# A change to a kernel

A Trainium2 kernel in raw Bass. Each change is traced through the code before it is run; then its result is given, and at the end why.

## The inputs

From the reference program:

~~~python
D_MODEL = 1024
BATCH = 1
SEQ = 512
DEPTH = 1
ROPE_THETA = 500000.0
EPS = 1e-6
Q_BLOCK = 128
A_HEADS = 8
A_KV_HEADS = 2
A_HEAD_DIM = 64
A_ROT_DIM = A_HEAD_DIM // 4
IDX_HEADS = 8
IDX_DIM = 64
IDX_ROT_DIM = IDX_DIM // 4
INDEX_TOPK_MAX = 256
B_HEADS = 8
B_Q_RANK = 256
B_KV_RANK = 128
B_NOPE_DIM = 64
B_ROPE_DIM = 32
B_V_DIM = 64
D_FF = 2816
CONV_WIDTH = 3
A_Q_W = A_HEADS * A_HEAD_DIM
A_KV_W = A_KV_HEADS * A_HEAD_DIM
IDX_Q_W = IDX_HEADS * IDX_DIM
B_OUT_W = B_HEADS * B_V_DIM
IN_SPLITS = [A_Q_W, A_KV_W, A_KV_W, IDX_Q_W, IDX_DIM, IDX_HEADS,
             B_Q_RANK, B_KV_RANK, B_ROPE_DIM, D_MODEL, D_MODEL]
IN_PROJ_W = int(sum(IN_SPLITS))
IN_OFFSETS = [int(o) for o in np.cumsum(IN_SPLITS)[:-1]]
N_META = 16
GRID_W = 64
HEAD_DIM = 64
BLOCK = 128
A_HEADS_2 = 4
NA_ROWS_MAX = 8
NA_COLS = 16
C_HEADS = 8
C_KV_HEADS = 2
WINDOW = 128
T5_BUCKETS = 32
T5_MAX_DIST = 128
N_BRANCH = 3
BRANCH_W = 512
A_COLS = 3 * A_HEADS_2 * 2 * HEAD_DIM
NEG = -1e30
def setup_inputs(seed=0):
    out = dict(first_inputs(seed))
    for name, value in second_inputs(seed + 1).items():
        if name != "x":
            out[name + "_2"] = value
    return out
def setup_inputs(seed=0):
    import zlib
    import numpy as np
    out = dict(_drawn_inputs(seed))
    spreads = {}
    factors = {'norm_mix_g': 3.638,
     'idx_k_norm_g': 4.987,
     'q_a_norm_g': 8.0,
     'kv_a_norm_g': 8.0,
     'norm_ffn_g': 3.201,
     'conv_b': 5.322,
     'lambda_q2_2': 4.402,
     'lambda_k2_2': 8.0,
     'subln_gain_2': 2.935,
     'sink_logits_2': 8.0,
     'norm_ffn2_2': 3.074}
    for name, (base, spread) in spreads.items():
        noise = np.random.default_rng([zlib.crc32(name.encode()), seed]).standard_normal(out[name].shape)
        drawn = base * np.exp(spread * noise) if base else spread * noise
        out[name] = __import__('jax').numpy.asarray(drawn.astype(out[name].dtype))
    for name, factor in factors.items():
        out[name] = (out[name] * factor).astype(out[name].dtype)
    return out
~~~

## The kernel

This version passes the check below. Parts that the changes do not touch are left out, as marked.

~~~python
from contextlib import ExitStack
import math
import numpy as np
import concourse.bass as bass
from concourse import mybir
P = 128
D = 1024
SEQ = 512
META = 16
T = META + SEQ
KT = D // P
D_FF = 2816
F_TILES = D_FF // P
HALF = F_TILES // 2
# ... lines 15 to 17 left out
NEG = -1e30
# ... lines 19 to 36 left out
GAIN = {}
# ... lines 38 to 55 left out
    def turn(period, rot, rows, first=0):
# ... lines 57 to 70 left out
PHASES = [("setup",),
# ... lines 72 to 77 left out
NORMS = {"norm_mix_2": (KT, P, True)}
def items(n0, n1):
    e = {}
    for s, k in ((0, n0), (1, n1)):
        e.update({f"raw_in{s}": 32 * k, f"hi_ready{s}": 2 * k, f"split{s}": 2 * k, f"item_done{s}": k, f"acc_free{s}": k})
# ... lines 83 to 88 stand in the diff
    return phase[0] == "proj_out" or (phase[0] == "down" and phase[2] == 1)
def norm_events(count, split):
    e = {"table_in": 1, "sq_used": 1, "root_ready": 1, "rstd_ready": 1}
# ... lines 92 to 99 left out
def share_tiles(items, numbers, places, apart=()):
    tiles = [(n, k) for n in numbers for k in range(items[n][3])]
    at, out = 0, []
    for j in range(places):
        end, mine = (j + 1) * len(tiles) // places, []
# ... lines 105 to 120 left out
    def dense(n, first=0, end=None):
# ... lines 122 to 223 left out
    at = order.index(("rope", items.index(("aq", "A1", 3, KT))))
# ... lines 225 to 227 left out
FRONT_TURNED = {e: x for x, e in enumerate(e for e in FRONT_ORDER if e[0] in ("turn", "vturn", "oturn"))}
# ... lines 229 to 242 left out
BRANCHES = ("A2", "B2", "C2")
TURNS = [(name, i) for name in BRANCHES for i in range(4)]
# ... lines 245 to 306 left out
    for turn, (name, i) in enumerate(TURNS):
# ... lines 308 to 315 left out
        before = BRANCHES[BRANCHES.index(name) - 1] if name != "A2" else None
# ... lines 317 to 355 left out
RING, SLOT = 4, T + META
# ... lines 357 to 370 left out
def split_parts(tiles):
    half = first_part(tiles)
    return [(0, half, 1), (half, tiles, 1)] if half < tiles else [(0, tiles, 2)]
def events(phase):
    kind = phase[0]
    if kind == "norm":
        count, _, split = NORMS[phase[1]]
# ... lines 378 to 381 left out
        e.update(s_full=48, scored=units, negm=units, probs=units, rinv=units, o_full=48, o_out=48,
                 o_hi=16, normal=32, pt_full=len(FRONT_TURNED), pt_a=len(FRONT_TURNED), o_low=4, turned=ropes, roped=ropes, rope_step=ropes,
                 cos_done=ropes, y_done=KT - 1, added=KT - 1, last_added=1, topped=4, x_hi=KT, x_lo=KT, small_sq=4, small_sum=3, small_root=3,
                 small_rstd=3, small_diag=3, small_bcast=3, small_tmp=3, small_hi=3, small_lo=3, key_ready=1, iw_full=1, iw_ready=1, dots_full=16,
                 relu_ready=32, isc_added=32, causal_in=1)
# ... lines 387 to 391 left out
        e.update(s_full=count["pair"], meta_scored=32, scored=UNITS, negm=UNITS, probs=UNITS, lam_step=16, mixed=32,
                 pt_full=len(TURNED), pt_a=len(TURNED), meta_full=len(META_TURNED),
                 meta_out=len(META_TURNED), o_low=4, o_full=48, rinv=16 + 64, o_out=48, o_hi=32, normal=64,
                 sink_exp=32, sink_sum=32, squares_in=4, o_root=4, o_rstd=4, o_scaled=4, gate_ready=gates,
                 y_done=branches - 1, added=15, last_added=1, bias_ok=32, meta_zero=1)
        e.update({f"bias_in{r}": bias_landed(max(b for b in range(80) if b % RING == r)) for r in range(RING)})
        return 1, e
    if kind == "resplit":
        return 1, {"xhi_ready": KT, "xn_ready": KT}
    if kind in ("proj_out", "down"):
# ... lines 402 to 412 stand in the diff
            e.update({"conv_last": 2, "conv_mid": 2, "conv_done": 2})
        return HALF, e
# ... lines 415 to 421 stand in the diff
        return {"table_in": 1, "sq_used": 1, "root_ready": 1, "rstd_ready": 1}
    if phase == ("down", 1, 0):
# ... lines 424 to 426 left out
class Tally:
    def __init__(self, engine):
        self.engine, self.turn = engine, 0
    def enter(self, index):
        self.before, self.turn = {}, 0
        for ph in PHASES[:index]:
            turns, e = events(ph)
            for name, k in e.items():
                self.before[name] = self.before.get(name, 0) + turns * k
            for name, k in events_once(ph).items():
                self.before[name] = self.before.get(name, 0) + k
# ... lines 438 to 443 stand in the diff
            body(turn)
        self.turn = 0
    def straight(self, turn, body):
        self.turn = turn
# ... lines 448 to 454 stand in the diff
            return item_tiles(ph)
    return 0, 0
VECTOR_LOADS, TABLE_LOADS = len(VECTORS) - 1 + 4, 9
EVENTS = sorted({name for ph in PHASES for name in [*events(ph)[1], *events_once(ph)]})
def build(nc, A, out):
    with ExitStack() as ctx:
        def sb(name, shape, dt=F32):
            return ctx.enter_context(nc.sbuf_tensor(name, shape, dt))
        def flat(ap):
            return ap.rearrange("p a b -> p (a b)")
        h = sb("h", [P, KT, T])
        xn_hi = sb("xn_hi", [P, KT, T], F32R)
# ... lines 467 to 473 stand in the diff
        qbuf = sb("qbuf", [P, 2, T])
        kbuf = sb("kbuf", [P, 2, T])
        vT = sb("vT", [P, T])
        v_tok = sb("v_tok", [P, 5, P])
# ... lines 478 to 487 stand in the diff
        conv = sb("conv", [P, 4, 2 * F_TILES])
# ... lines 489 to 494 stand in the diff
        cq_hi, cq_lo = hid_hi[:, 4:6, :], hid_lo[:, 4:6, :]
        ckv_hi, ckv_lo = hid_hi[:, 6:7, :], hid_lo[:, 6:7, :]
        outputs = {"B1": (hid_hi[:, 0:4, :], hid_lo[:, 0:4, :]), "A1": (hid_hi[:, 7:11, :], hid_lo[:, 7:11, :]),
# ... lines 498 to 511 left out
        tmp = [pt[:, b, :, :].rearrange("p a b -> p (a b)")[:, 0:T] for b in range(2)]
        square_sum = vT[:, :]
        root, rstd = vT[:, :], flat(v_tok[:, :, :])[:, 0:T]
# ... lines 515 to 521 left out
        scaled = [qbuf[:, s, :] for s in range(2)]
        gain_square, gain_sum = [bias[:, 0, s, :] for s in range(2)], bias[:, 0, 2, :]
        joined_sum, first_root, first_rstd = bias[:, 0, 3, :], bias[:, 0, 4, :], bias[:, 1, 0, :]
        joined_root = bias[:, 1, 3, :]
# ... lines 526 to 531 stand in the diff
        lines_u, lines_m = flat_bias[96:108, LINE:2 * LINE], flat_bias[64:76, LINE:2 * LINE]
        vec_rows = flat(o_tok[:, :, :])[0:64, 0:P]
        conv_rows = flat(o_tok[:, :, :])[0:2 * F_TILES, P:5 * P].rearrange("p (w f) -> p w f", w=4)
# ... lines 535 to 551 left out
        eps, eps_squared = small[:, 34:35], small[:, 35:36]
        posq_i, posq = small[:, 36:40].bitcast(I32), small[:, 40:44]
        table = small[0:32, 48:60]
        acc = ctx.enter_context(nc.psum_tensor("acc", [P, 4, 512], F32))
        sco = ctx.enter_context(nc.psum_tensor("sco", [P, 4, 512], F32))
# ... lines 557 to 565 left out
        S = {name: ctx.enter_context(nc.semaphore(name)) for name in EVENTS}
# ... lines 567 to 569 left out
        const_in, gain_in, gain_turned, gain_ready, meta_in, load_in = (
            ctx.enter_context(nc.semaphore(s)) for s in
            ("const_in", "gain_in", "gain_turned", "gain_ready", "meta_in", "load_in"))
        x_squared, x_rooted, x_inverted, x_scaled, x_copied, x_copied_act = (
            ctx.enter_context(nc.semaphore(s)) for s in
            ("x_squared", "x_rooted", "x_inverted", "x_scaled", "x_copied", "x_copied_act"))
        fills, x_turned, vec_turned, vec_copied, lines_full = (
            ctx.enter_context(nc.semaphore(s)) for s in
# ... lines 578 to 580 left out
        dve_setup, out_turned, out_copied, out_scaled, bias_zero, rotary_in = (
            ctx.enter_context(nc.semaphore(s)) for s in
# ... lines 583 to 595 left out
        w_up = {1: by_rows(A["w_up"]), 2: by_rows(A["w_ffn1_in_2"]), 3: by_rows(A["w_ffn2_in_2"])}
# ... lines 597 to 607 left out
        def banks(ps, first, blk, rows=slice(0, P)):
            return ps[rows, first, 0:SEQ] if blk == 1 else ps[rows, first:first + 2, 0:T // 2]
# ... lines 610 to 652 left out
        def _(sp):
# ... lines 654 to 727 left out
            for index, ph in enumerate(PHASES):
# ... lines 729 to 770 left out
                elif kind == "proj_out":
                    def turn(i):
                        rows(0, 1, w_out[ph[1]], i * (2 * P), KT)
# ... lines 774 to 779 stand in the diff
                        rows(1, 1, w_up[ph[1]], i * P + (ph[2] * HALF * P + D_FF), KT)
                        if ph == ("up", 1, 0):
                            copy_row(lines_dram.ap(), line_dram.ap()[1], i, LINE, P)
                    n.loop(0, HALF, turn)
                    if ph == ("up", 1, 1):
# ... lines 785 to 790 stand in the diff
                        if ph == ("down", 1, 0):
                            for head in range(2):
                                copy_row(near_dram.ap(), line_dram.ap()[0, 4:12], i * 2 + head, NEAR, P)
# ... lines 794 to 797 left out
            for j in range(4):
                sp.wait_ge(out_copied, j + 1)
                sp.wait_ge(out_scaled, j + 1)
                sp.dma_start(out[0, P * j:P * j + P, :], x_out[:, j, :]).then_inc(out_done, 16)
            sp.wait_ge(out_done, 64)
        @block.gpsimd
        def _(pool):
            n = Tally(pool)
            pool.memset(ones[:, :], 1.0).then_inc(fills, 1)
            pool.memset(vec_rows, 0.0).then_inc(fills, 1)
            pool.memset(eps_squared, EPS * EPS)
            pool.memset(eps, EPS).then_inc(fills, 1)
            pool.memset(square_sum, 0.0)
# ... lines 811 to 819 stand in the diff
                            if ph == ("down", 1, 1):
                                pool.wait_ge(S["gain_sq_ready"], n.at("gain_sq_ready", s + 1))
                                pool.wait_ge(S["gain_sq_added"], n.at("gain_sq_added", s))
                                if first and s == 0:
                                    ins = pool.tensor_copy(gain_sum[:, META:T], gain_square[s][:, META:T])
                                else:
                                    ins = pool.tensor_tensor(gain_sum[:, META:T], gain_sum[:, META:T],
                                                             gain_square[s][:, META:T], ALU.add)
                                ins.then_inc(S["gain_sq_added"], 1)
                            pool.wait_ge(S["sq_ready"], n.at("sq_ready", s + 1))
                            pool.wait_ge(S["sq_added"], n.at("sq_added", s))
                            if first and s == 0:
                                ins = pool.tensor_copy(square_sum[:, c0:T], probs[:, s, c0:T])
                            else:
                                ins = pool.tensor_tensor(square_sum[:, c0:T], square_sum[:, c0:T], probs[:, s, c0:T],
# ... lines 835 to 886 left out
        def _(pe):
# ... lines 888 to 905 left out
            def sums(number):
                if number == 2:
                    pe.wait_ge(S["sums_joined"], n.at("sums_joined", 1))
                    pe.matmul(sco[:, 2, :], ones[:, :], joined_sum[:, META:T], start=True, stop=True)
                    pe.matmul(sco[:, 3, 0:META], ones[:, :], gain_sum[:, 0:META], start=True, stop=True).then_inc(
                        S["sq_used"], 1)
                    pe.matmul(sco[:, 1, :], ones[:, :], square_sum[:, META:T], start=True, stop=True).then_inc(
                        S["sq_used"], 1)
                else:
# ... lines 915 to 920 stand in the diff
                    slot, k = j % 2, k_of_item(j)
                    if first == 0:
                        pe.wait_ge(S[f"split{slot}"], n.at(f"split{slot}", 2 * k - 1))
                        pe.wait_ge(S[f"acc_free{slot}"], n.at(f"acc_free{slot}", k - 1))
# ... lines 925 to 1299 left out
            for index, ph in enumerate(PHASES):
# ... lines 1301 to 1316 left out
                elif kind == "norm":
                    bridge(14)
                    pe.wait_ge(S["sq_added"], n.at("sq_added", 0))
# ... lines 1320 to 1322 left out
                    mm.then_inc(S["sq_used"], 1)
                    bridge(26)
                elif kind == "front":
                    front()
                elif kind == "mixers":
# ... lines 1328 to 1333 stand in the diff
                    def place(t):
                        return merged_tile(ph[1], t) if kind == "proj_out" else t
# ... lines 1336 to 1354 left out
        def _(act):
            n = Tally(act)
            def split_hi(slot, k, tiles):
                act.wait_ge(S[f"raw_in{slot}"], n.at(f"raw_in{slot}", 32 * k))
                act.wait_ge(S[f"item_done{slot}"], n.at(f"item_done{slot}", k - 1))
# ... lines 1360 to 1365 stand in the diff
            def norm(name, blk):
                count, rows, split = NORMS[name]
                src, hi, _ = norm_of(name, blk)
                c0 = META if blk == 1 else 0
                table_for(ACT.Sqrt)
                act.wait_ge(S["sq_used"], n.at("sq_used", 1))
                act.wait_ge(S["rstd_ready"], n.at("rstd_ready", 0))
                act.activation(span(root, blk), banks(sco, 2, blk), ACT.Sqrt, scale=1.0 / (count * rows),
                               bias=eps).then_inc(S["root_ready"], 1)
# ... lines 1375 to 1663 left out
            for index, ph in enumerate(PHASES):
# ... lines 1665 to 1697 left out
                elif kind == "final":
                    act.wait_ge(S["sq_used"], n.at("sq_used", 1))
                    act.activation(x_root, sco[:, 2, 0:4], ACT.Sqrt, scale=1.0 / D, bias=eps).then_inc(S["root_ready"], 1)
                    act.wait_ge(S["rstd_ready"], n.at("rstd_ready", 1))
                    for j in range(4):
                        act.wait_ge(out_turned, j + 1)
                        act.activation(x_out[:, j, 0:SEQ], left_banks[j], ACT.Identity, scale=x_rstd[:, j:j + 1]).then_inc(
                            out_copied, 1)
                elif kind == "resplit":
                    c0 = META
                    for k in range(KT):
                        last = k == KT - 1
                        act.wait_ge(S["last_added" if last else "added"],
# ... lines 1711 to 1719 stand in the diff
                            if sums_squares(ph):
                                c0 = META if blk == 1 else 0
                                act.wait_ge(S[f"acc_free{s}"], n.at(f"acc_free{s}", 1))
                                act.wait_ge(S["sq_added"], n.at("sq_added", 0))
# ... lines 1724 to 1730 left out
                            if ph == ("down", 3, 1):
                                act.activation(one(h[:, bass.ds(i * 2 + s, 1), META:T]),
                                               one(h[:, bass.ds(i * 2 + s, 1), META:T]), ACT.Identity,
                                               scale=gains[:, bass.ds(i * 2 + (GAIN["final_norm_2"] + s), 1)]).then_inc(
                                    S["plain_ready"], 1)
                            if ph in UNSCALED:
                                act.activation(one(xn_hi[:, bass.ds(i * 2 + s, 1), META:T]),
                                               one(h[:, bass.ds(i * 2 + s, 1), META:T]), ACT.Identity,
                                               scale=gains[:, bass.ds(i * 2 + (UNSCALED[ph] + s), 1)]).then_inc(
# ... lines 1740 to 1793 left out
        def _(dve):
# ... lines 1795 to 1835 left out
            def split_lo(slot, k, tiles):
                done = 2 * k - 2
                for a, b, parts in split_parts(tiles):
                    done += parts
# ... lines 1840 to 1845 stand in the diff
                g = GAIN[name]
                c0 = META if blk == 1 else 0
                for ev in ("tmp_ready", "plain_ready", "xn_ready"):
                    dve.wait_ge(S[ev], n.at(ev, 0))
                dve.wait_ge(S["root_ready"], n.at("root_ready", 1))
                dve.reciprocal(rstd[:, c0:T], root[:, c0:T]).then_inc(S["rstd_ready"], 1)
                dve.wait_ge(S["rstd_ready"], n.at("rstd_ready", 1))
                for k in range(count + 1):
                    if k < count:
# ... lines 1855 to 1857 left out
                        dst = tmp[k % 2] if split else hi(k)
# ... lines 1859 to 2232 left out
            for index, ph in enumerate(PHASES):
# ... lines 2234 to 2254 left out
                elif kind == "final":
                    dve.wait_ge(S["root_ready"], n.at("root_ready", 1))
                    dve.reciprocal(x_rstd, x_root).then_inc(S["rstd_ready"], 1)
                    dve.wait_ge(S["rstd_ready"], n.at("rstd_ready", 1))
# ... lines 2259 to 2262 left out
                elif kind == "resplit":
                    c0 = META
                    for k in range(KT):
                        dve.wait_ge(S["xhi_ready"], n.at("xhi_ready", k + 1))
# ... lines 2267 to 2276 stand in the diff
                            dve.scalar_tensor_tensor(out=x, in0=banks(acc, 2 * s, blk), scalar=factor, in1=x,
                                                     op0=ALU.mult, op1=ALU.add).then_inc(S[f"acc_free{s}"], 1)
                            if tiles[s]:
                                split_lo(s, 2, tiles[s])
                            if ph in UNSCALED:
                                at = bass.ds(i * 2 + s, 1)
                                dve.wait_ge(S["xhi_ready"], n.at("xhi_ready", s + 1))
# ... lines 2284 to 2383 left out
    arrays.update(c_square=square, c_onehot=onehot, c_band=band)
# ... lines 2385 to 2390 left out
~~~

## The check

Each version is built for the chip and then run in the instruction-level simulator with its race detector on. The run must end, and the outputs must be finite and agree with the reference within bounds. A version can fail by a data race, a semaphore race, a deadlock, NaN or inf, wrong values, a read of memory that it has not written, or a refusal by the build. The simulator fills memory that was never written with NaN and refuses most reads of bytes that still belong to an earlier tile.

## Change 1, to the kernel above

~~~diff
--- before.py
+++ after.py
@@ -83,6 +83,12 @@
     return e
 SUMMED = ("norm_mix_2",)
 UNSCALED = {("proj_out", 1): GAIN["norm_ffn_g"], ("down", 1, 1): N_VEC, ("proj_out", 2): GAIN["norm_ffn2_2"]}
+PAIRED = (3,)
+PRODUCTS = ("a11", "a12", "s2", "s1", "s3", "a22", "s4")
+def paired(phase):
+    return phase[0] == "up" and phase[1] in PAIRED
+def feeds_pairs(phase):
+    return phase == ("proj_out", 2) and 3 in PAIRED
 def columns_of(phase):
     return 2 if phase == ("up", 2, 0) or phase == ("up", 2, 1) or phase[0:2] == ("down", 2) else 1
 def sums_squares(phase):
@@ -402,11 +408,17 @@
         e = {**items(1, 1), **({"sq_ready": 2, "sq_added": 2} if sums_squares(phase) else {})}
         if phase in UNSCALED:
             e.update({"xhi_ready": 2, "xn_ready": 2})
+        if feeds_pairs(phase):
+            e.update({"z_ready": 2, "t_made": 4, "t_hi": 4, "t_ready": 4})
         if phase == ("down", 1, 1):
             e.update({"gain_sq_ready": 2, "gain_sq_added": 2})
         if phase == ("down", 3, 1):
             e.update({"plain_ready": 2})
         return 4, e
+    if paired(phase):
+        return HALF, {"s_made": 4, "block_hi": 7, "block_split": 7, "product": 7,
+                      "copied": 4, "joined": 3, "value_half": 1, "gate_scaled": 1, "value_scaled": 1, "hid_hi": 1, "hid_ready": 1,
+                      "silu_ready": 1, "hid_ready_f32": 1}
     if kind == "up":
         e = {**items(1, 1), "hid_hi": 1, "hid_ready": 1, "silu_ready": 1, "hid_ready_f32": 1}
         if phase[1] == 1:
@@ -415,7 +427,12 @@
     if kind == "final":
         return 1, {"sq_used": 1, "root_ready": 1, "rstd_ready": 1}
     return 1, {}
+def landings(r):
+    return ("other_in" if r % 2 == 0 else "raw_in"), 32 * (r // 2 + 1)
 def events_once(phase):
+    if paired(phase):
+        totals = {"other_in0": 192, "other_in1": 192, "raw_in0": 160, "raw_in1": 160}
+        return totals if phase[2] else {**totals, "table_in": 1, "sq_used": 1, "root_ready": 1, "rstd_ready": 1}
     if phase == ("up", 2, 0):
         return {"table_in": 1, "sums_joined": 1, "sq_used": 2, "root_ready": 2, "rstd_ready": 2, "h_scaled": KT}
     if phase[0] == "up" and phase[2] == 0:
@@ -438,6 +455,8 @@
         self.turns, self.each = events(PHASES[index])
     def at(self, event, k):
         return self.turn * self.each.get(event, 0) + (self.before.get(event, 0) + k)
+    def of(self, event, turn, k):
+        return self.before.get(event, 0) + turn * self.each.get(event, 0) + k
     def loop(self, first, last, body):
         with self.engine.Fori(first, last) as turn:
             self.turn = turn
@@ -448,7 +467,7 @@
         body(turn)
         self.turn = 0
 def item_tiles(phase):
-    return (HALF, HALF) if phase[0] == "down" else (KT, KT)
+    return (HALF, HALF) if phase[0] == "down" else (0, 0) if paired(phase) else (KT, KT)
 def more_tiles(index):
     for ph in PHASES[index + 1:]:
         if ph[0] in ("mixers", "proj_out", "up", "down"):
@@ -467,7 +486,6 @@
         xn_lo = sb("xn_lo", [P, KT, T], F32R)
         hid_hi = sb("hid_hi", [P, HALF, T], F32R)
         hid_lo = sb("hid_lo", [P, HALF, T], F32R)
-        merged = sb("merged", [P, KT, T])
         raw = [sb(f"raw{s}", [P, HALF, P]) for s in range(2)]
         w_hi = [sb(f"w_hi{s}", [P, HALF, P], F32R) for s in range(2)]
         w_lo = [sb(f"w_lo{s}", [P, HALF, P], F32R) for s in range(2)]
@@ -478,10 +496,6 @@
         probs = sb("probs", [P, 2, T])
         pt = sb("pt", [P, 2, 5, P])
         o_tok = sb("o_tok", [P, 5, P])
-        bias = sb("bias", [P, 2, 5, T])
-        aux = sb("aux", [P, 7 * SEQ + 32])
-        cos_a, sin_a = aux[:, 0:SEQ], aux[:, SEQ:2 * SEQ]
-        cos_b, sin_b = aux[0:96, 2 * SEQ:3 * SEQ], aux[0:96, 3 * SEQ:4 * SEQ]
         const = sb("const", [P, 3 * P + 2 + GRID_W])
         ones = sb("ones", [P, P])
         gains = sb("gains", [P, N_VEC + KT])
@@ -489,6 +503,15 @@
         small = sb("small", [P, 72])
         index_w = sb("index_w", [P, 4, 8])
         stats = sb("stats", [P, 44])
+        with ExitStack() as mixing:
+            merged = mixing.enter_context(nc.sbuf_tensor("merged", [P, KT, T], F32))
+            bias = mixing.enter_context(nc.sbuf_tensor("bias", [P, 2, 5, T], F32))
+        t_hi, t_lo = sb("t_hi", [P, 3, 4, T // 2], F32R), sb("t_lo", [P, 3, 4, T // 2], F32R)
+        wx_hi, wx_lo = sb("wx_hi", [P, 12, P], F32R), sb("wx_lo", [P, 12, P], F32R)
+        sb("rest", [P, 96])
+        aux = sb("aux", [P, 7 * SEQ + 32])
+        cos_a, sin_a = aux[:, 0:SEQ], aux[:, SEQ:2 * SEQ]
+        cos_b, sin_b = aux[0:96, 2 * SEQ:3 * SEQ], aux[0:96, 3 * SEQ:4 * SEQ]
         eye, turn_a, turn_b = const[:, 0:P], const[:, P:2 * P], const[0:96, 2 * P:2 * P + 96]
         freq_a, freq_b = const[:, 3 * P:3 * P + 1], const[0:96, 3 * P + 1:3 * P + 2]
         columns = const[:, 3 * P + 2:3 * P + 2 + GRID_W]
@@ -526,6 +549,30 @@
         meta_z, meta_square = (bias[:, 1, 1 + s, 0:KT * META].rearrange("p (k t) -> p k t", k=KT) for s in range(2))
         x_tok = flat(merged[:, :, :])[:, 0:4 * D].rearrange("p (j d) -> p j d", j=4)
         meta_tok = flat(probs[:, :, :])[0:META, 0:D]
+        def even_odd(ap):
+            return ap.rearrange("p (k e) m -> p e k m", e=2)
+        def tiles_at(n):
+            return aux[:, n * P:(n + KT) * P].rearrange("p (k m) -> p k m", k=KT)
+        pair_raw = [[tiles_at(0), tiles_at(KT)], [raw[0][:, 0:KT, :], raw[1][:, 0:KT, :]]]
+        s_sums = {name: aux[:, (16 + 4 * j) * P:(20 + 4 * j) * P].rearrange("p (k m) -> p k m", k=4)
+                  for j, name in enumerate(("s1", "s2", "s4"))}
+        block_hi = [wx_hi[:, 0:4, :], wx_hi[:, 4:8, :], wx_hi[:, 8:12, :], w_hi[0][:, 0:4, :], w_hi[0][:, 4:8, :],
+                    w_hi[1][:, 0:4, :], w_hi[1][:, 4:8, :]]
+        block_lo = [wx_lo[:, 0:4, :], wx_lo[:, 4:8, :], wx_lo[:, 8:12, :], w_lo[0][:, 0:4, :], w_lo[0][:, 4:8, :],
+                    w_lo[1][:, 0:4, :], w_lo[1][:, 4:8, :]]
+        copies = [one_row[:, b * (T // 2):(b + 1) * (T // 2)] for one_row in [flat(kbuf[:, :, :])] for b in range(4)]
+        t_sums = [one_row[:, b * (T // 2):(b + 1) * (T // 2)] for one_row in [flat(kbuf[:, :, :])] for b in range(4)]
+        def block_source(name, r):
+            gate, value = (even_odd(x) for x in pair_raw[r % 2])
+            return {"a11": gate[:, 0], "a12": gate[:, 1], "s3": value[:, 0], "a22": value[:, 1]}.get(name, s_sums.get(name))
+        def moving_of(name, j, first, half):
+            if name in ("a11", "s1"):
+                c = first if name == "a11" else first + half
+                return [x[:, 2 * j, c:c + half] for x in (xn_hi, xn_lo)]
+            if name in ("a12", "s4"):
+                c = first if name == "a12" else first + half
+                return [x[:, 2 * j + 1, c:c + half] for x in (xn_hi, xn_lo)]
+            return [x[:, ("s2", "s3", "a22").index(name), j, 0:half] for x in (t_hi, t_lo)]
         isc = [bias[:, 0, 1 + j, META:T] for j in range(4)]
         flat_bias = bias[:, :, :, :].rearrange("p a b c -> p (a b c)")
         onehot, band = flat_bias[0:32, 0:LINE], flat_bias[96:108, 0:LINE]
@@ -774,6 +821,22 @@
                         rows(1, 1, w_out[ph[1]], i * (2 * P) + P, KT)
                     n.straight(0, turn)
                     n.loop(1, 4, turn)
+                elif paired(ph):
+                    def pair_rows(r):
+                        if r == 0 and ph[2] == 0:
+                            sp.wait_ge(S["last_added"], n.at("last_added", 0))
+                        if r == 1:
+                            for s in range(2):
+                                sp.wait_ge(S[f"split{s}"], n.at(f"split{s}", 0))
+                        sp.wait_ge(S["block_split"], n.at("block_split", -7 if r >= 2 else -7 * r))
+                        for s in range(2):
+                            c = (ph[2] * HALF + r) * P + s * D_FF
+                            for first in (0, 4):
+                                sp.dma_start(pair_raw[r % 2][s][:, first:first + 4, :],
+                                             w_up[ph[1]][:, first:first + 4, c:c + P]).then_inc(
+                                                 S[f"{landings(r)[0]}{s}"], 16)
+                    for r in range(HALF):
+                        n.straight(r, pair_rows)
                 elif kind == "up":
                     def turn(i):
                         rows(0, 1, w_up[ph[1]], i * P + ph[2] * HALF * P, KT)
@@ -785,6 +848,8 @@
                         copy_row(lines_dram.ap(), line_dram.ap()[1], HALF, LINE, P)
                 elif kind == "down":
                     w = w_down[ph[1]][:, ph[2] * HALF:(ph[2] + 1) * HALF, :]
+                    if ph[1] in PAIRED:
+                        sp.wait_ge(S["block_split"], n.at("block_split", -7))
                     def turn(i):
                         rows(0, 1, w, i * (2 * P), HALF)
                         rows(1, 1, w, i * (2 * P) + P, HALF)
@@ -811,9 +876,78 @@
             pool.memset(rpb_pad, NEG).then_inc(fills, 1)
             for s in range(2):
                 pool.memset(raw[s][:, :, :], 0.0).then_inc(fills, 1)
+            def sum_blocks(r, ahead):
+                done = 4 * ahead
+                gate, value = (even_odd(x) for x in pair_raw[r % 2])
+                kind, landed = landings(r)
+                for s in range(2):
+                    pool.wait_ge(S[f"{kind}{s}"], n.at(f"{kind}{s}", landed))
+                pool.wait_ge(S["block_split"], max(0, n.at("block_split", 7 * ahead - 3)))
+                pool.tensor_tensor(s_sums["s1"], value[:, 0], value[:, 1], ALU.add).then_inc(S["s_made"], 1)
+                pool.wait_ge(S["s_made"], n.at("s_made", done + 1))
+                pool.tensor_tensor(s_sums["s2"], s_sums["s1"], gate[:, 0], ALU.subtract).then_inc(S["s_made"], 1)
+                pool.tensor_tensor(value[:, 0], gate[:, 0], value[:, 0], ALU.subtract).then_inc(S["s_made"], 1)
+                pool.wait_ge(S["s_made"], n.at("s_made", done + 2))
+                pool.wait_ge(S["block_split"], n.at("block_split", 7 * ahead))
+                pool.tensor_tensor(s_sums["s4"], gate[:, 1], s_sums["s2"], ALU.subtract).then_inc(S["s_made"], 1)
             for index, ph in enumerate(PHASES):
                 n.enter(index)
-                if sums_squares(ph):
+                if paired(ph):
+                    first, last = (META, T) if columns_of(ph) == 1 else (0, T)
+                    def scale_value(r):
+                        pool.wait_ge(S["joined"], n.of("joined", r, 2))
+                        pool.wait_ge(S["value_half"], n.of("value_half", r, 1))
+                        if r == 0:
+                            pool.wait_ge(S["rstd_ready"], n.of("rstd_ready", 0, 1 if ph[2] == 0 else 0))
+                        pool.tensor_tensor(scaled[1][:, first:last], scaled[1][:, first:last], rstd[:, first:last],
+                                           ALU.mult).then_inc(S["value_scaled"], 1)
+                    def join_value(r):
+                        half = (T - first) // 2
+                        pool.wait_ge(S["copied"], n.of("copied", r, 4))
+                        pool.wait_ge(S["hid_ready_f32"], n.of("hid_ready_f32", r, 0))
+                        pool.tensor_tensor(scaled[1][:, first + half:T], copies[2][:, 0:half], copies[3][:, 0:half],
+                                           ALU.add).then_inc(S["value_half"], 1)
+                    def pool_turn(r):
+                        if r > 0:
+                            scale_value(r - 1)
+                        if r + 1 < HALF:
+                            sum_blocks(r + 1, 1)
+                        join_value(r)
+                    for r in range(HALF):
+                        n.straight(r, pool_turn)
+                    scale_value(HALF - 1)
+                if ph[0] == "down" and index + 1 < len(PHASES) and paired(PHASES[index + 1]) and not sums_squares(ph):
+                    n.straight(3, lambda i: sum_blocks(0, 0))
+                if feeds_pairs(ph):
+                    half = SEQ // 2
+                    def feed(i):
+                        z = [qbuf[:, s, META:T] for s in range(2)]
+                        t1, t2, t3, t4 = (x[:, 0:half] for x in t_sums)
+                        if i == 3:
+                            sum_blocks(0, 0)
+                        pool.wait_ge(S["z_ready"], n.at("z_ready", 1))
+                        pool.wait_ge(S["t_ready"], n.at("t_ready", 0))
+                        pool.tensor_tensor(t1, z[0][:, half:SEQ], z[0][:, 0:half], ALU.subtract).then_inc(S["t_made"], 1)
+                        add_square(i, 0)
+                        pool.wait_ge(S["z_ready"], n.at("z_ready", 2))
+                        pool.wait_ge(S["t_made"], n.at("t_made", 1))
+                        pool.tensor_tensor(t2, z[1][:, half:SEQ], t1, ALU.subtract).then_inc(S["t_made"], 1)
+                        pool.tensor_tensor(t3, z[1][:, half:SEQ], z[0][:, half:SEQ], ALU.subtract).then_inc(S["t_made"], 1)
+                        pool.wait_ge(S["t_made"], n.at("t_made", 2))
+                        pool.tensor_tensor(t4, z[1][:, 0:half], t2, ALU.subtract).then_inc(S["t_made"], 1)
+                        add_square(i, 1)
+                    def add_square(i, s):
+                        pool.wait_ge(S["sq_ready"], n.at("sq_ready", s + 1))
+                        pool.wait_ge(S["sq_added"], n.at("sq_added", s))
+                        if i == 0 and s == 0:
+                            ins = pool.tensor_copy(square_sum[:, META:T], probs[:, s, META:T])
+                        else:
+                            ins = pool.tensor_tensor(square_sum[:, META:T], square_sum[:, META:T], probs[:, s, META:T],
+                                                     ALU.add)
+                        ins.then_inc(S["sq_added"], 1)
+                    for i in range(4):
+                        n.straight(i, feed)
+                elif sums_squares(ph):
                     c0 = META if columns_of(ph) == 1 else 0
                     def add(i, first=False, tiles=2):
                         for s in range(tiles):
@@ -915,6 +1049,43 @@
                     pe.wait_ge(S["sq_added"], n.at("sq_added", 0))
                     pe.matmul(sco[:, 2, :], ones[:, :], square_sum[:, META:T], start=True, stop=True).then_inc(
                         S["sq_used"], 1)
+            def pairs(ph, r):
+                first = META if columns_of(ph) == 1 else 0
+                half = (T - first) // 2
+                banks_of = (0, 1, 0, 2, 0, 3, 2)
+                for b, name in enumerate(PRODUCTS):
+                    pe.wait_ge(S["block_split"], n.of("block_split", r, b + 1))
+                    if name == "a11":
+                        pe.wait_ge(S["copied"], n.of("copied", r, 0))
+                    elif name == "a12":
+                        pe.wait_ge(S["joined"], n.of("joined", r, -2 if r else 0))
+                    elif name == "a22":
+                        pe.wait_ge(S["joined"], n.of("joined", r, -1 if r else 0))
+                    elif name == "s2":
+                        pe.wait_ge(S["copied"], n.of("copied", r, 1))
+                    elif name == "s1":
+                        pe.wait_ge(S["joined"], n.of("joined", r, 0))
+                    elif name == "s3":
+                        pe.wait_ge(S["copied"], n.of("copied", r, 2))
+                    elif name == "s4":
+                        pe.wait_ge(S["copied"], n.of("copied", r, 3))
+                    for j in range(4):
+                        if r == 0 and ph[2] == 0:
+                            if name in ("a11", "a12"):
+                                pe.wait_ge(S["xn_ready"], n.of("xn_ready", 0, 2 * j + (1 if name == "a11" else 2) - KT))
+                            elif name != "s4":
+                                made = {"s1": 1, "s2": 2, "s3": 3, "a22": 4}[name]
+                                pe.wait_ge(S["t_ready"], n.of("t_ready", 0, 4 * j + made - 4 * 4))
+                        x_hi, x_lo = moving_of(name, j, first, half)
+                        for w, x in ((block_hi, x_hi), (block_hi, x_lo), (block_lo, x_hi)):
+                            mm = pe.matmul(sco[:, banks_of[b], 0:half], w[b][:, j, :], x,
+                                           start=(name in ("a11", "a12", "s1", "a22") and j == 0 and w is block_hi and x is x_hi),
+                                           stop=(j == 3 and w is block_lo), skip_group_check=name in ("s2", "s3", "s4"))
+                    mm.then_inc(S["product"], 1)
+                    if name == "a22" and r == 0 and ph[2] == 0:
+                        pe.wait_ge(S["sq_added"], n.of("sq_added", 0, 0))
+                        pe.matmul(acc[:, 3, :], ones[:, :], square_sum[:, META:T], start=True, stop=True).then_inc(
+                            S["sq_used"], 1)
             def front():
                 def dense(j, first, end):
                     kind, name, at, tiles = FRONT_ITEMS[j]
@@ -1328,6 +1499,9 @@
                     mixers()
                 elif kind == "final":
                     final()
+                elif paired(ph):
+                    for r in range(HALF):
+                        n.straight(r, lambda i: pairs(ph, i))
                 elif kind in ("proj_out", "up", "down"):
                     blk = columns_of(ph)
                     tiles, xh, xl = (KT, xn_hi, xn_lo) if kind == "up" else (item_tiles(ph)[0], hid_hi, hid_lo)
@@ -1360,6 +1534,103 @@
                 for a, b, parts in split_parts(tiles):
                     act.activation(w_hi[slot][:, a:b, :], raw[slot][:, a:b, :], ACT.Copy).then_inc(
                         S[f"hi_ready{slot}"], parts)
+            def block_rounded(j, r, ahead):
+                (kind, landed), name = landings(r), PRODUCTS[j]
+                if name in ("a11", "a12"):
+                    act.wait_ge(S[f"{kind}0"], n.at(f"{kind}0", landed))
+                elif name == "a22":
+                    act.wait_ge(S[f"{kind}1"], n.at(f"{kind}1", landed))
+                else:
+                    act.wait_ge(S["s_made"], n.at("s_made", 4 * ahead + {"s1": 1, "s2": 2, "s3": 3, "s4": 4}[name]))
+                act.activation(block_hi[j], block_source(name, r), ACT.Copy).then_inc(S["block_hi"], 1)
+            def first_blocks(first, last):
+                for j in range(first, last):
+                    act.wait_ge(S["product"], n.at("product", 0))
+                    if j >= 3:
+                        act.wait_ge(S["item_done0"], n.at("item_done0", 1))
+                    block_rounded(j, 0, 0)
+            def pairs(ph, r, following):
+                first = META if columns_of(ph) == 1 else 0
+                half = (T - first) // 2
+                def copy(which, bank, product):
+                    act.wait_ge(S["product"], n.of("product", r, product))
+                    if r == 0 and ph[2] == 0 and which == 0:
+                        act.wait_ge(S["t_ready"], n.of("t_ready", 0, 0))
+                    if r > 0 and which >= 2:
+                        act.wait_ge(S["value_half"], n.of("value_half", r - 1, 1))
+                    if r > 0 and which != 2:
+                        act.wait_ge(S["joined"], n.of("joined", r - 1, (1, 3, 0, 2)[which]))
+                    act.activation(copies[which][:, 0:half], sco[:, bank, 0:half], ACT.Copy).then_inc(S["copied"], 1)
+                def next_block(j):
+                    if r + 1 < HALF:
+                        act.wait_ge(S["product"], n.of("product", r, j + 1))
+                        block_rounded(j, r + 1, 1)
+                def next_items(slot):
+                    act.wait_ge(S[f"raw_in{slot}"], n.at(f"raw_in{slot}", 192))
+                    act.wait_ge(S["product"], n.of("product", r, 5 if slot == 0 else 7))
+                    for a, b, parts in split_parts(following[slot]):
+                        act.activation(w_hi[slot][:, a:b, :], raw[slot][:, a:b, :], ACT.Copy).then_inc(
+                            S[f"hi_ready{slot}"], parts)
+                def silu(turn):
+                    act.wait_ge(S["gate_scaled"], n.of("gate_scaled", turn, 1))
+                    act.wait_ge(S["hid_ready_f32"], n.of("hid_ready_f32", turn, 0))
+                    act.activation(vT[:, first:T], scaled[0][:, first:T], ACT.Silu).then_inc(S["silu_ready"], 1)
+                def round_hidden(turn):
+                    act.wait_ge(S["hid_ready_f32"], n.of("hid_ready_f32", turn, 1))
+                    act.activation(hid_hi[:, turn, first:T], tmp[0][:, first:T], ACT.Copy).then_inc(S["hid_hi"], 1)
+                if r == 0:
+                    act.wait_ge(S["item_done1"], n.of("item_done1", 0, 0))
+                act.wait_ge(S["product"], n.of("product", r, 0))
+                if r == 0:
+                    block_rounded(5, r, 0)
+                block_rounded(6, r, 0)
+                if r > 0:
+                    silu(r - 1)
+                copy(0, 0, 1)
+                next_block(0)
+                if r > 0:
+                    round_hidden(r - 1)
+                next_block(1)
+                copy(1, 0, 3)
+                next_block(2)
+                copy(2, 2, 4)
+                next_block(3)
+                copy(3, 0, 5)
+                next_block(4)
+                if r == 0 and ph[2] == 0:
+                    table_for(ACT.Sqrt)
+                    act.wait_ge(S["sq_used"], n.of("sq_used", 0, 1))
+                    act.wait_ge(S["rstd_ready"], n.of("rstd_ready", 0, 0))
+                    act.activation(root[:, META:T], acc[:, 3, :], ACT.Sqrt, scale=1.0 / D, bias=eps).then_inc(
+                        S["root_ready"], 1)
+                next_block(5)
+                if r + 1 == HALF:
+                    next_items(0)
+                    silu(r)
+                    next_items(1)
+                    round_hidden(r)
+            def feed_pairs(ph, i):
+                half = SEQ // 2
+                for s in range(2):
+                    if i < 3:
+                        split_hi(s, 2, KT)
+                    elif s == 0:
+                        first_blocks(0, 5)
+                    x = h[:, 2 * i + s, META:T]
+                    g = gains[:, UNSCALED[ph] + 2 * i + s:UNSCALED[ph] + 2 * i + s + 1]
+                    act.wait_ge(S[f"acc_free{s}"], n.at(f"acc_free{s}", 1))
+                    act.wait_ge(S["xn_ready"], n.at("xn_ready", 0))
+                    act.wait_ge(S["t_made"], n.at("t_made", 0))
+                    act.activation(qbuf[:, s, META:T], x, ACT.Identity, scale=g).then_inc(S["z_ready"], 1)
+                    end = half if s == 0 else SEQ
+                    act.activation(xn_hi[:, 2 * i + s, META:META + end], x[:, 0:end], ACT.Identity, scale=g).then_inc(
+                        S["xhi_ready"], 1)
+                    for k in ((1,) if s == 0 else (2, 3, 4)):
+                        act.wait_ge(S["t_made"], n.at("t_made", k))
+                        dst = (xn_hi[:, 2 * i, META + half:T] if k == 1 else t_hi[:, k - 2, i, 0:half])
+                        act.activation(dst, t_sums[k - 1][:, 0:half], ACT.Copy).then_inc(S["t_hi"], 1)
+                    act.wait_ge(S["sq_added"], n.at("sq_added", 0))
+                    act.activation(probs[:, s, META:T], x, ACT.Square).then_inc(S["sq_ready"], 1)
             def table_for(func, k=1):
                 act.wait_ge(S["table_in"], n.at("table_in", k - 1))
                 act.activation(small[0:1, 71:72], small[0:1, 34:35], func).then_inc(S["table_in"], 1)
@@ -1711,9 +1982,17 @@
                                     n.at("last_added", 0) if last else n.at("added", k + 2 - KT))
                         act.activation(hid_hi[:, merged_tile(ph[1], k), c0:T], merged[:, k, c0:T], ACT.Copy).then_inc(
                             S["xhi_ready"], 1)
+                elif paired(ph):
+                    for r in range(HALF):
+                        n.straight(r, lambda i: pairs(ph, i, following))
+                elif feeds_pairs(ph):
+                    for i in range(4):
+                        n.straight(i, lambda i: feed_pairs(ph, i))
                 elif kind in ("proj_out", "down"):
                     blk = columns_of(ph)
                     def turn(i, tiles=own):
+                        if tiles == (0, 0) and index + 1 < len(PHASES) and paired(PHASES[index + 1]):
+                            first_blocks(0, 5)
                         for s in range(2):
                             if tiles[s]:
                                 split_hi(s, 2, tiles[s])
@@ -1840,6 +2119,91 @@
                     dve.wait_ge(S[f"hi_ready{slot}"], n.at(f"hi_ready{slot}", done))
                     dve.tensor_tensor(w_lo[slot][:, a:b, :], raw[slot][:, a:b, :],
                                       w_hi[slot][:, a:b, :].bitcast(F32), ALU.subtract).then_inc(S[f"split{slot}"], parts)
+            def block_lowered(j, r, ahead):
+                dve.wait_ge(S["block_hi"], n.at("block_hi", 7 * ahead + j + 1))
+                dve.tensor_tensor(block_lo[j], block_source(PRODUCTS[j], r), block_hi[j].bitcast(F32),
+                                  ALU.subtract).then_inc(S["block_split"], 1)
+            def pairs(ph, r, following):
+                first = META if columns_of(ph) == 1 else 0
+                half = (T - first) // 2
+                left, right = slice(first, first + half), slice(first + half, T)
+                def bank(b):
+                    return sco[:, b, 0:half]
+                def gate_joined(turn):
+                    dve.wait_ge(S["product"], n.of("product", turn, 7))
+                    dve.wait_ge(S["copied"], n.of("copied", turn, 2))
+                    dve.tensor_tensor(scaled[0][:, right], bank(2), copies[1][:, 0:half], ALU.add).then_inc(S["joined"], 1)
+                def scale_gate(turn):
+                    dve.wait_ge(S["joined"], n.of("joined", turn, 3))
+                    dve.tensor_tensor(scaled[0][:, first:T], scaled[0][:, first:T], rstd[:, first:T], ALU.mult).then_inc(
+                        S["gate_scaled"], 1)
+                def hidden(turn):
+                    dve.wait_ge(S["silu_ready"], n.of("silu_ready", turn, 1))
+                    dve.wait_ge(S["value_scaled"], n.of("value_scaled", turn, 1))
+                    dve.tensor_tensor(tmp[0][:, first:T], vT[:, first:T], scaled[1][:, first:T], ALU.mult).then_inc(
+                        S["hid_ready_f32"], 1)
+                def lower_hidden(turn):
+                    dve.wait_ge(S["hid_hi"], n.of("hid_hi", turn, 1))
+                    dve.tensor_tensor(hid_lo[:, turn, first:T], tmp[0][:, first:T], hid_hi[:, turn, first:T].bitcast(F32),
+                                      ALU.subtract).then_inc(S["hid_ready"], 1)
+                def next_block(j):
+                    if r + 1 < HALF:
+                        block_lowered(j, r + 1, 1)
+                if r > 0:
+                    gate_joined(r - 1)
+                    if r == 1 and ph[2] == 0:
+                        dve.wait_ge(S["root_ready"], n.of("root_ready", 0, 1))
+                        dve.reciprocal(rstd[:, first:T], root[:, first:T]).then_inc(S["rstd_ready"], 1)
+                        dve.wait_ge(S["rstd_ready"], n.of("rstd_ready", 0, 1))
+                    scale_gate(r - 1)
+                block_lowered(5, r, 0)
+                block_lowered(6, r, 0)
+                if r > 0:
+                    hidden(r - 1)
+                dve.wait_ge(S["product"], n.of("product", r, 2))
+                dve.wait_ge(S["copied"], n.of("copied", r, 1))
+                dve.tensor_tensor(scaled[0][:, left], bank(1), copies[0][:, 0:half], ALU.add).then_inc(S["joined"], 1)
+                next_block(0)
+                if r > 0:
+                    lower_hidden(r - 1)
+                next_block(1)
+                next_block(2)
+                next_block(3)
+                next_block(4)
+                dve.wait_ge(S["product"], n.of("product", r, 6))
+                dve.wait_ge(S["copied"], n.of("copied", r, 4))
+                dve.tensor_tensor(scaled[1][:, left], bank(3), copies[3][:, 0:half], ALU.add).then_inc(S["joined"], 1)
+                if r + 1 == HALF:
+                    split_lo(0, 1, following[0])
+                    gate_joined(r)
+                    scale_gate(r)
+                    hidden(r)
+                    lower_hidden(r)
+                    split_lo(1, 1, following[1])
+            def feed_pairs(ph, i):
+                half = SEQ // 2
+                def t_lowered(k):
+                    hi, lo = ((x[:, 2 * i, META + half:T] for x in (xn_hi, xn_lo)) if k == 1 else
+                              (x[:, k - 2, i, 0:half] for x in (t_hi, t_lo)))
+                    dve.wait_ge(S["t_hi"], n.at("t_hi", k))
+                    dve.tensor_tensor(lo, t_sums[k - 1][:, 0:half], hi.bitcast(F32), ALU.subtract).then_inc(S["t_ready"], 1)
+                for s in range(2):
+                    x = h[:, 2 * i + s, META:T]
+                    dve.wait_ge(S[f"item_done{s}"], n.at(f"item_done{s}", 1))
+                    dve.scalar_tensor_tensor(out=x, in0=banks(acc, 2 * s, 1), scalar=0.5, in1=x, op0=ALU.mult,
+                                             op1=ALU.add).then_inc(S[f"acc_free{s}"], 1)
+                    if i < 3:
+                        split_lo(s, 2, KT)
+                    elif s == 0:
+                        for j in range(5):
+                            block_lowered(j, 0, 0)
+                    end = META + (half if s == 0 else SEQ)
+                    dve.wait_ge(S["xhi_ready"], n.at("xhi_ready", s + 1))
+                    dve.wait_ge(S["z_ready"], n.at("z_ready", s + 1))
+                    dve.tensor_tensor(xn_lo[:, 2 * i + s, META:end], qbuf[:, s, META:end],
+                                      xn_hi[:, 2 * i + s, META:end].bitcast(F32), ALU.subtract).then_inc(S["xn_ready"], 1)
+                    for k in ((1,) if s == 0 else (2, 3, 4)):
+                        t_lowered(k)
             def norm(name, blk):
                 count, rows, split = NORMS[name]
                 src, hi, lo = norm_of(name, blk)
@@ -2267,10 +2631,19 @@
                         m = merged_tile(ph[1], k)
                         dve.tensor_tensor(hid_lo[:, m, c0:T], merged[:, k, c0:T], hid_hi[:, m, c0:T].bitcast(F32),
                                           ALU.subtract).then_inc(S["xn_ready"], 1)
+                elif paired(ph):
+                    for r in range(HALF):
+                        n.straight(r, lambda i: pairs(ph, i, following))
+                elif feeds_pairs(ph):
+                    for i in range(4):
+                        n.straight(i, lambda i: feed_pairs(ph, i))
                 elif kind in ("proj_out", "down"):
                     blk = columns_of(ph)
                     factor = 0.5 if ph != ("down", 1, ph[2] if kind == "down" else 0) else 1.0
                     def turn(i, tiles=own):
+                        if tiles == (0, 0) and index + 1 < len(PHASES) and paired(PHASES[index + 1]):
+                            for j in range(5):
+                                block_lowered(j, 0, 0)
                         for s in range(2):
                             dve.wait_ge(S[f"item_done{s}"], n.at(f"item_done{s}", 1))
                             x = span(one(h[:, bass.ds(i * 2 + s, 1), :]), blk)
~~~

### Trace

1. The hunks in order.
   - `PAIRED`, `PRODUCTS`, `paired`, `feeds_pairs`: up 3 becomes a seven-product scheme, fed by proj_out 2.
   - `events`, `events_once`, `landings`: new counts. `of` addresses another turn. `item_tiles` gives (0,0).
   - Buffers: `merged` and `bias` are closed early, and `t_hi/t_lo`, `wx_hi/wx_lo`, `rest` follow; `aux` moves.
   - Views: `pair_raw` (aux, raw), `s_sums` (aux), blocks (wx, w_hi, w_lo), `copies`/`t_sums` (kbuf).
   - SP: `pair_rows` and a wait in down. Pool: `sum_blocks`, `feed`, joins. PE: `pairs` on sco banks 0-3 and acc bank 3. ACT and DVE: block rounding, copies, joins, `feed_pairs`.

2. Space. `merged` 8·528·4 = 16896 plus `bias` 2·5·528·4 = 21120 gives 38016 bytes. The new tensors: 2·12672 + 2·6144 + 384 = 38016. The total is unchanged. Aux has 3616 floats; `s_sums` ends at 28·128 = 3584, so it fits.

3. Does `t_hi` overwrite live `merged`? Resplit reads it on ACT and DVE. `feed_pairs` has `act.wait_ge(S["xn_ready"], n.at("xn_ready", 0))`, which covers all eight resplit subtractions, each after its ACT read. `t_lo` is written after `t_hi`. Aux is filled after `last_added`. The mixers' own last reads of bias and aux are in omitted lines and are not guessed at.

4. Algebra. A11, A12 are gate even/odd and A21, A22 value even/odd. Pool forms s1=A21+A22, s2=s1-A11, s3=A11-A21, s4=A12-s2, and t1=B12-B11, t2=B22-t1, t3=B22-B12, t4=B21-t2. The last is the negative of the textbook term, so C21 adds a22·t4. Bank 0 holds P1, then +s2t2, then +s3t3; bank 2 holds s1t1, then +s4B22. Joins: C11 = bank 1 + copy 0, C12 = bank 2 + copy 1, C21 = bank 3 + copy 3, C22 = copy 2 + copy 3. All four are right. `moving_of` reads t1 from the right half of even tiles, where `feed_pairs` stores it.

5. PSUM accumulation. Only a11, a12, s1, a22 have `start` at j = 0. The Trainium skill's PSUM page says the first matmul's flag clears only its own bank and later ones add where bits are set; starting bank 1 therefore leaves P1 intact. Partial reads lie between synchronised steps: s2 waits `copied` 1, s3 waits 2, s4 waits 3. Next round a11 waits all four copies, a12 `3r-2`, a22 `3r-1`, s1 `3r` joins. DVE's order is C11, C21, then C12 in the next turn, so those counts name the right readers. `gate_joined` waits only `copied` 2, but needs product 7, itself after `copied` 3; ACT and DVE do not meet in bank 2.

6. Landings. Even r: 6·32 = 192; odd r: 5·32 = 160, matching `events_once`. r=0 waits block_split at `before`; r=1 waits old raw splits; r=2 waits 7, r=6 waits 35, r=10 waits 63, so each slot's previous round is fully lowered. Can the next down load meet the wait for raw_in 160? Its issue follows `n.at("block_split", -7)`, 70 in up (3,0), which needs round 9 consumed. `next_items` then waits 192.

7. Block counts. In proj_out turn 3, or down turn 3, blocks 0..4 of round 0 are made; turn r adds 5,6 of r and 0..4 of r+1, except the last. That totals 77 on ACT and DVE. Round 0's s_made 1..4 come from the preceding phase, which has no such event in its own table. Reuse of w_hi[0] waits `item_done0` and later products 4 and 5; w_hi[1] waits `item_done1` at r=0 and products 6 and 7 later.

8. Can Pool overwrite sums too early? Round r+1 waits `7r+4`: a11, a12, s2, s1 of round r lowered, so s1 and s2 are free. s4 waits `7r+7`. The in-place s3 follows `s_made` +1, so s1 has read value[:,0]. At the down phase, 77-3 = 74 reads the same way.

9. Feed, turn 0: z0, t1, xn_hi and t_hi, square, Pool add; then z1, t2..t4. Turn 3 starts with `sum_blocks(0, 0)`, whose waits are only DMA and satisfied counts and Pool's own `s_made`; ACT's `first_blocks` needs s_made 1..3 and item_done0; DVE adds into h before lowering. No wait points back. Overwrites of qbuf wait xn_ready and t_made; of kbuf, t_ready. At up, `copy` 0 waits every t_ready.

10. PE at r=0: a11 j=0 waits xn_ready before-8+1, and a12 j=3 waits before. t_ready 4j+1..4j+4-16 matches the order t1..t4. s4 has no wait, but reads odd tiles already waited for by a12 on the same queue.

11. Cycle check, turn r=5. DVE joins gate 4 after product 7 of round 4, scales it and lowers 5,6. ACT rounds block 6 after Pool's s4, which needed count 35 from DVE's turn 4. Then silu(4), copy 0, next block 0, `round_hidden(4)`; DVE's `hidden(4)` needs `value_scaled`, first on Pool in that turn. PE needs only blocks 0..4 first. No cycle appears. In turn 10 ACT rounds slot 0, runs silu(10), then slot 1; DVE follows the same order, and Pool ends with `scale_value(10)`.

12. vT is square sum, root and silu output. PE's sum follows `sq_added`; root follows `sq_used`; silu(0) follows `gate_scaled`, hence the reciprocal. `copies` are rewritten only after their readers: joined (1,3,-,2) and value_half. scaled[0] is rewritten after `hidden(r-1)`, which waited silu. scaled[1]'s right half waits `hid_ready_f32`.

13. Operands: each PSUM read by DVE has one PSUM input, and Pool touches only SBUF, as the skill's PSUM rules require. Each half is 256 fp32 columns, within one bank. Everything read from t_hi (0:256) is written.

14. No fault follows from the printed lines. The riskiest new access is the aliasing over merged, bias and aux, closed for the visible readers by the xn_ready and last_added waits; omitted mixer lines leave some doubt. The forecast is that it will pass.

Verdict before the run: it passes the check (chance of passing: 77 in 100).

### Result

The version passed the check. It also gave the right result on a Trainium2 chip.

## Why change 1 passed

A near version was refused by the build:

~~~text
AssertionError: tensor_tensor: in0 and in1 cannot both be in PSUM; an instruction reads at most one non-scalar input from PSUM (copy one to SBUF first)
  line 2617, in _: n.straight(r, lambda i: pairs(ph, i, following))
  line 462, in straight: body(turn)
  line 2617, in <lambda>: n.straight(r, lambda i: pairs(ph, i, following))
  line 2156, in pairs: dve.tensor_tensor(scaled[1][:, left], bank(0), bank(3), ALU.add).then_inc(S["joined"], 1)
~~~

From that version to this one (the hunks that bear on the fault; 8 others are left out):

~~~diff
--- before.py
+++ after.py
@@ -556,5 +561,5 @@
         block_lo = [wx_lo[:, 0:4, :], wx_lo[:, 4:8, :], wx_lo[:, 8:12, :], w_lo[0][:, 0:4, :], w_lo[0][:, 4:8, :],
                     w_lo[1][:, 0:4, :], w_lo[1][:, 4:8, :]]
-        copies = [one_row[:, b * (T // 2):(b + 1) * (T // 2)] for one_row in [flat(kbuf[:, :, :])] for b in range(3)]
+        copies = [one_row[:, b * (T // 2):(b + 1) * (T // 2)] for one_row in [flat(kbuf[:, :, :])] for b in range(4)]
         t_sums = [one_row[:, b * (T // 2):(b + 1) * (T // 2)] for one_row in [flat(kbuf[:, :, :])] for b in range(4)]
         def block_source(name, r):
@@ -889,9 +896,16 @@
                     first, last = (META, T) if columns_of(ph) == 1 else (0, T)
                     def scale_value(r):
-                        pool.wait_ge(S["joined"], n.of("joined", r, 3))
+                        pool.wait_ge(S["joined"], n.of("joined", r, 2))
+                        pool.wait_ge(S["value_half"], n.of("value_half", r, 1))
                         if r == 0:
                             pool.wait_ge(S["rstd_ready"], n.of("rstd_ready", 0, 1 if ph[2] == 0 else 0))
                         pool.tensor_tensor(scaled[1][:, first:last], scaled[1][:, first:last], rstd[:, first:last],
                                            ALU.mult).then_inc(S["value_scaled"], 1)
+                    def join_value(r):
+                        half = (T - first) // 2
+                        pool.wait_ge(S["copied"], n.of("copied", r, 4))
+                        pool.wait_ge(S["hid_ready_f32"], n.of("hid_ready_f32", r, 0))
+                        pool.tensor_tensor(scaled[1][:, first + half:T], copies[2][:, 0:half], copies[3][:, 0:half],
+                                           ALU.add).then_inc(S["value_half"], 1)
                     def pool_turn(r):
                         if r > 0:
@@ -899,4 +913,5 @@
                         if r + 1 < HALF:
                             sum_blocks(r + 1, 1)
+                        join_value(r)
                     for r in range(HALF):
                         n.straight(r, pool_turn)
@@ -1042,4 +1057,8 @@
                     pe.wait_ge(S["block_split"], n.of("block_split", r, b + 1))
                     if name == "a11":
+                        pe.wait_ge(S["copied"], n.of("copied", r, 0))
+                    elif name == "a12":
+                        pe.wait_ge(S["joined"], n.of("joined", r, -2 if r else 0))
+                    elif name == "a22":
                         pe.wait_ge(S["joined"], n.of("joined", r, -1 if r else 0))
                     elif name == "s2":
@@ -1539,6 +1557,8 @@
                     if r == 0 and ph[2] == 0 and which == 0:
                         act.wait_ge(S["t_ready"], n.of("t_ready", 0, 0))
-                    if r > 0:
-                        act.wait_ge(S["joined"], n.of("joined", r - 1, (1, 4, 2)[which]))
+                    if r > 0 and which >= 2:
+                        act.wait_ge(S["value_half"], n.of("value_half", r - 1, 1))
+                    if r > 0 and which != 2:
+                        act.wait_ge(S["joined"], n.of("joined", r - 1, (1, 3, 0, 2)[which]))
                     act.activation(copies[which][:, 0:half], sco[:, bank, 0:half], ACT.Copy).then_inc(S["copied"], 1)
                 def next_block(j):
@@ -1576,4 +1596,5 @@
                 copy(2, 2, 4)
                 next_block(3)
+                copy(3, 0, 5)
                 next_block(4)
                 if r == 0 and ph[2] == 0:
@@ -2149,10 +2170,8 @@
                 next_block(2)
                 next_block(3)
-                dve.wait_ge(S["product"], n.of("product", r, 5))
-                dve.wait_ge(S["copied"], n.of("copied", r, 3))
-                dve.tensor_tensor(scaled[1][:, right], bank(0), copies[2][:, 0:half], ALU.add).then_inc(S["joined"], 1)
                 next_block(4)
                 dve.wait_ge(S["product"], n.of("product", r, 6))
-                dve.tensor_tensor(scaled[1][:, left], bank(0), bank(3), ALU.add).then_inc(S["joined"], 1)
+                dve.wait_ge(S["copied"], n.of("copied", r, 4))
+                dve.tensor_tensor(scaled[1][:, left], bank(3), copies[3][:, 0:half], ALU.add).then_inc(S["joined"], 1)
                 if r + 1 == HALF:
                     split_lo(0, 1, following[0])
~~~

The easiest place to break was joining the value halves. In the near version the value's left half was `bank(0)` plus `bank(3)`, two PSUM inputs of one VectorE `tensor_tensor`. The build's message names exactly that line, and the rule is the message's: at most one non-scalar input from PSUM. The Trainium skill's PSUM page gives the same limit and says the chip would read the second input as zeros without an error. The near version was not run on a chip.

Here `copy(3, 0, 5)` has ScalarE move the finished sum in bank 0 into `copies[3]`, and the join reads `bank(3), copies[3][:, 0:half]` after `copied` 4 and `product` 6. The right half, formerly `bank(0)` plus `copies[2]` on VectorE, becomes Pool's `join_value`, both inputs in SBUF.

The extra copy needs protection of its own. a11 waits `n.of("copied", r, 0)`, which is 4r, before restarting bank 0. a12 waits 3r-2 joins and a22 3r-1, before restarting banks 1 and 3. `copies[3]` has two readers, so its rewrite waits both `value_half` and the second `joined` of the previous round.

The trace in hindsight. Step 13 decided it, "each PSUM read by DVE has one PSUM input"; step 5's recounted waits support it. Step 7 is false for ACT in "turn r adds 5,6 of r and 0..4 of r+1": ACT rounds block 5 of r+1 already in turn r, and 5 itself only at r = 0; 5 + 1 + 11 + 60 is still 77. Step 11 is false in "DVE follows the same order": in turn 10 DVE runs `lower_hidden(r)` before `split_lo(1, ...)`, while ACT runs `next_items(1)` before `round_hidden(r)`. It is harmless, since `next_items(1)` waits only for its load and product 7. The doubt in steps 3 and 14 over omitted mixer lines is settled for this version by the pass and the chip run.

To carry over. When a VectorE two-input operation combines partial sums from matmuls, check that at most one tensor input is in PSUM; when one sum is copied to SBUF instead, recount the waits that free its bank and its copy for every reader.
